# A change to a kernel

A Trainium2 kernel in Tile. Each change is traced through the code before it is run; then its result is given, and at the end why.

## The inputs

From the reference program:

~~~python
D_MODEL = 1024
BATCH = 1
SEQ = 256
DEPTH = 2
N_A_LAYERS = DEPTH // 2
N_B_LAYERS = DEPTH - N_A_LAYERS
EXPAND = 2
D_A = EXPAND * D_MODEL
POOL_WINDOWS = (2, 4, 8, 16)
N_POOL_GROUPS = len(POOL_WINDOWS)
POOL_GW = D_A // N_POOL_GROUPS
ATTN_PAIRS = ((128, 1), (512, 4), (2048, 16))
N_GROUPS = len(ATTN_PAIRS)
N_HEADS = 16
HEAD_DIM = D_MODEL // N_HEADS
D_B = N_HEADS * HEAD_DIM
BLK = 128
DN_ALPHA = (2 * DEPTH) ** 0.25
DN_BETA = (8 * DEPTH) ** -0.25
LN_EPS = 1e-5
NEG_INF = -1e30
GRID_W = 64
CTX_LEN = 256
HEAD_DIM_2 = 64
ROPE_THETA = 10000.0
ROPE_FREQS = HEAD_DIM_2 // 4
Q_BLOCK = 128
A_HEADS = 8
A_KV_HEADS = 2
B_HEADS = 4
B_V_DIM = 2 * HEAD_DIM_2
C_HEADS = 8
C_KV_HEADS = 2
C_WINDOW = 128
D_HEADS = 8
NA_ROWS = 8
NA_COLS = 16
EVEN_SPLITS = (A_HEADS * HEAD_DIM_2, A_KV_HEADS * HEAD_DIM_2, A_KV_HEADS * HEAD_DIM_2,
               2 * B_HEADS * HEAD_DIM_2, 2 * B_HEADS * HEAD_DIM_2, B_HEADS * B_V_DIM)
IN_WIDTH = sum(EVEN_SPLITS)
EPS = 1e-6
def setup_inputs(seed=0):
    out = dict(first_inputs(seed))
    for name, value in second_inputs(seed + 1).items():
        if name != "x":
            out[name + "_2"] = value
    return out
def setup_inputs(seed=0):
    import zlib
    import numpy as np
    out = dict(_drawn_inputs(seed))
    spreads = {}
    factors = {'scale_a': 3.795,
     'qk_norm_a_2': 8.0,
     'diff_subln_2': 6.116,
     'sink_c_2': 8.0,
     'rpb_d_2': 8.0}
    for name, (base, spread) in spreads.items():
        noise = np.random.default_rng([zlib.crc32(name.encode()), seed]).standard_normal(out[name].shape)
        drawn = base * np.exp(spread * noise) if base else spread * noise
        out[name] = __import__('jax').numpy.asarray(drawn.astype(out[name].dtype))
    for name, factor in factors.items():
        out[name] = (out[name] * factor).astype(out[name].dtype)
    return out
~~~

## The kernel

This version passes the check below. Parts that the changes do not touch are left out, as marked.

~~~python
import itertools
import numpy as np
import concourse.bass as bass
import concourse.tile as tile
from concourse import mybir
F32 = mybir.dt.float32
F32R = mybir.dt.float32r
AF = mybir.ActivationFunctionType
ALU = mybir.AluOpType
AX = mybir.AxisListType
PSUM = bass.MemoryType.PSUM
DRAM = bass.MemoryType.DRAM
ALPHA = 4.0 ** 0.25
DIL = ((128, 1), (512, 4), (2048, 16))
NEG = -1e30
LAM0 = 0.2
def host_constants():
    c = {}
    c["ident"] = np.eye(128, dtype=np.float32)
    t = np.arange(256)
    inv = np.stack([1.0 / np.minimum(t + 1, w) for w in (2, 4, 8, 16)]).astype(np.float32)
    c["inv_cnt"] = inv.reshape(1, 4, 256)
# ... lines 23 to 54 left out
def ahead(by):
    def deco(fn):
        def run(self, *a, **k):
            with self.tc.high_priority(by):
                return fn(self, *a, **k)
        return run
    return deco
class Kern:
    def __init__(self, tc, I, out, dbg=None):
        self.tc, self.nc, self.I, self.out = tc, tc.nc, I, out
        self.dbgo = dbg or {}
        self.clock = 0.0
        self.due = []
        self.sides = []
        self.budget = 0.0
        self.ratio = 0.0
        self.marks = set()
        self.mupto = 99
        self.nload = 0
        self.lo = "D"
    def dbg(self, name, ap):
        if name in self.dbgo:
            self.nc.gpsimd.dma_start(self.dbgo[name], ap)
    def defer(self, delay, fn):
        self.due.append((self.clock + delay, fn))
    def run_due(self, everything=False):
        while self.due and (everything or self.due[0][0] <= self.clock):
            _, fn = self.due.pop(0)
            fn()
    def tick(self, us):
        self.clock += us
        self.run_due()
        if self.sides:
            self.budget += us * self.ratio
            while self.budget > 0 and self.sides:
                self.step()
    def step(self):
        gen = self.sides.pop(0)
        try:
            self.budget -= next(gen)
            self.sides.append(gen)
        except StopIteration:
            pass
    def weave(self, gen, ratio, delay=0.0):
        if not self.sides:
            self.budget = 0.0
        self.sides.append(self.after_due(gen))
        self.ratio = ratio
        self.budget -= delay * ratio
    def after_due(self, gen):
        self.run_due(True)
        yield from gen
    def drain(self):
        while self.sides:
            self.step()
    def flush(self):
        self.run_due(True)
        self.drain()
    def stream(self, src):
        nc = self.nc
        k, c = src.shape[1], src.shape[2]
        n = k * c
        ws = self.wp.tile([128, 1024], F32, name="ws", tag="ws", bufs=4)
        nc.sync.dma_start(ws[:, :n].rearrange("p (k c) -> p k c", k=k), src)
        wh = self.wp.tile([128, 1024], F32R, name="wh", tag="wh", bufs=5)
        nc.scalar.copy(wh[:, :n], ws[:, :n])
        wl = self.wp.tile([128, 1024], F32R, name="wl", tag="wl", bufs=5)
        self.nload += 1
        if self.lo[self.nload % len(self.lo)] == "P":
            for i in range(0, n, 512):
                c = slice(i, i + 512)
                nc.gpsimd.tensor_tensor(wl[:, c], ws[:, c], wh[:, c].bitcast(F32), op=ALU.subtract)
        else:
            nc.vector.tensor_sub(wl[:, :n], ws[:, :n], wh[:, :n].bitcast(F32))
        return (wh[:, :n].rearrange("p (k c) -> p k c", k=k),
                wl[:, :n].rearrange("p (k c) -> p k c", k=k))
    def split(self, src, hi, lo):
        self.nc.scalar.copy(hi, src)
        self.nc.vector.tensor_sub(lo, src, hi.bitcast(F32))
    def fm(self, dt=F32R):
        return self.fmp.tile([128, 512], dt, name="fm", tag="fm")
    def fms(self, n, dt=F32R):
        return [self.fm(dt) for _ in range(n)]
    def ps(self, tag):
        return self.pp.tile([128, 512], F32, name="ps", tag="P", bufs=8)
    def t4(self):
        return self.tp.tile([128, 1024], F32, name="t4", tag="t4", bufs=2)
    def t2(self):
        return self.tp.tile([128, 512], F32, name="t2", tag="t2", bufs=5)
    def t1(self):
        return self.b2.tile([128, 256], F32, name="t1", tag="t1", bufs=4)
    def sm(self, n=8):
        return self.smp.tile([128, 8], F32, name="sm", tag="sm")[:, :n]
    def rstd(self, ss, scale, eps, extra=None):
        nc = self.nc
        n = ss.shape[-1]
        v = self.sm(n)
        if extra is None:
            nc.vector.tensor_scalar(v, ss, scale, eps, op0=ALU.mult, op1=ALU.add)
        else:
            nc.vector.tensor_scalar(v, ss, eps, extra, op0=ALU.add, op1=ALU.add)
        r = self.sm(n)
        with self.tc.high_priority(100):
            self.pow = nc.gpsimd.tensor_tensor(r, v, self.mhalf[:, :n], op=ALU.pow)
        return r
    def bcast_load(self, src):
        t = self.gbp.tile([128, 1024], F32, name="gb", tag="gb", bufs=2)
        self.nc.sync.dma_start(t, src.partition_broadcast(128))
        return t
    def mm3(self, ps, a, b, start, stop):
        nc = self.nc
        nc.tensor.matmul(ps, a[0], b[0], start=start, stop=False)
        nc.tensor.matmul(ps, a[0], b[1], start=False, stop=False)
        nc.tensor.matmul(ps, a[1], b[0], start=False, stop=stop)
# ... lines 169 to 197 left out
    def mods_loads(self, seq):
        nc = self.nc
        n = 0
        for l, run in seq:
            c0 = run[0] * 512
            for kt in range(8):
                rows = self.I["w_mod_2"][l, kt * 128:(kt + 1) * 128]
                tl = []
                for j in range(0, len(run), 2):
                    if n in self.mw:
                        t = self.b2.tile([128, 1024], F32, name="mw", tag="mw", bufs=2)
                        nc.sync.dma_start(t, rows[:, c0 + j * 512:c0 + j * 512 + 1024])
                        tl += [t[:, 0:512], t[:, 512:1024]]
                    else:
                        for m in (j, j + 1):
                            t = self.fm(F32)
                            nc.sync.dma_start(t, rows[:, c0 + m * 512:c0 + m * 512 + 512])
                            tl.append(t)
                n += 1
                self.mloaded = n
                yield tl
    def mfetch(self, n, upto=None):
        if upto is not None:
            self.mupto = upto
        for _ in range(n):
            if self.mloaded < self.mupto:
                self.mqueue.append(next(self.mload))
    def more(self, n):
        for _ in range(n):
            self.tick(next(self.M, 0.0))
    def mods(self, seq):
        nc, I = self.nc, self.I
        for l, run in seq:
            modc = self.modc[l]
            n = len(run)
            m = 32 * n
            c0 = run[0] * 512
            ps = self.ps("M")
            for kt in range(8):
                if not self.mqueue:
                    self.mqueue.append(next(self.mload))
                tl = self.mqueue.pop(0)
                for j in range(n):
                    nc.tensor.matmul(ps[32 * j:32 * j + 32, :], self.S[:, kt, :], tl[j],
                                     start=kt == 0, stop=kt == 7, tile_position=(0, 32 * j))
                self.mfetch(1)
                yield 0.94
            mr = self.fm(F32)
            nc.vector.tensor_copy(mr[:m], ps[:m])
            yield 0.0
            pt = self.ps("M")
            for k in range(4):
                nc.tensor.transpose(pt[:, k * 128:k * 128 + m], mr[:m, k * 128:(k + 1) * 128], self.ident[:m, :m])
            v = pt.rearrange("p (k j r) -> p r j k", k=4, j=4)[:, :, 0:n]
            bias = self.V2[:, l * 48 + run[0] * 4:l * 48 + (run[0] + n) * 4].rearrange("p (j k) -> p j k", j=n)
            for i in range(2):
                d = modc[:, i, run[0] * 4:(run[0] + n) * 4].rearrange("p (j k) -> p j k", j=n)
                nc.vector.tensor_add(d, v[:, i], bias)
            for which, cc, col, nrm in ((0, 2, 8, 0), (1, 8, 32, 2)):
                if cc in run:
                    for i in range(2):
                        nc.vector.scalar_tensor_tensor(self.ma[l][:, i, which], modc[:, i, col:col + 8], 1.0,
                                                       self.ncol(l, nrm), op0=ALU.add, op1=ALU.mult)
            for w, cc in ((0, 4), (1, 10)):
                if cc in run:
                    self.defer(6.0, lambda l=l, w=w, cc=cc: self.gate_rows(l, w, cc))
            yield 0.44
    def gate_rows(self, l, w, cc):
        nc = self.nc
        g = self.smp.tile([128, 16], F32, name="gc", tag="gc", bufs=1)
        c = 96 + l * 16 + w * 8
        nc.vector.tensor_mul(g.rearrange("p (i k) -> p i k", i=2), self.modc[l][:, :, cc * 4:cc * 4 + 8],
                             self.V2[:, c:c + 8].unsqueeze(1).to_broadcast([128, 2, 8]))
        ps = self.ps("M")
        nc.tensor.transpose(ps[:16, :128], g, self.ident)
        r = self.smp.tile([16, 128], F32, name="gr", tag="gr", bufs=1)
        nc.vector.tensor_copy(r, ps[:16, :128])
        nc.gpsimd.dma_start(self.gsc[l][w].rearrange("(r c) -> r c", c=128), r)
    def gate_tile(self, l, which, i):
        return self.bcast_load(self.gsc[l][which][i * 1024:i * 1024 + 1024])
    def ncol(self, l, n):
        o = {(0, 0): 32, (0, 2): 40, (1, 0): 48, (1, 2): 56}[(l, n)]
        return self.V[:, o:o + 8]
    def setup(self):
        nc, I = self.nc, self.I
        self.ident = self.cst.tile([128, 128], F32, name="ident")
        nc.sync.dma_start(self.ident, I["ident"])
        self.identr = self.cst.tile([128, 128], F32R, name="identr")
        nc.gpsimd.tensor_copy(self.identr, self.ident)
        self.xt = []
        for t in range(2):
            x = self.xtp.tile([128, 1024], F32, name="xt", tag="xt")
            nc.sync.dma_start(x, I["x"][0, t * 128:(t + 1) * 128])
            self.xt.append(x)
        rows = self.cst.tile([80, 128], F32, name="rows")
        r = 0
        for src in (I["scale_a"][0], I["ln_g"][0], I["ln_b"][0], I["norm_g_2"][0, 0], I["norm_g_2"][0, 2],
                    I["norm_g_2"][1, 0], I["norm_g_2"][1, 2], I["c_2"][0], I["c_ctx_2"]):
            n = src.shape[0] // 128
            nc.gpsimd.dma_start(rows[r:r + n], src.rearrange("(r c) -> r c", c=128))
            r += n
        rows2 = self.fm(F32)[:, 0:128]
        nc.gpsimd.dma_start(rows2[0:96], I["b_mod_2"].rearrange("l (r c) -> (l r) c", c=128))
        for l in range(2):
            for w in range(2):
                r = 96 + l * 16 + w * 8
                nc.gpsimd.dma_start(rows2[r:r + 8], I["norm_g_2"][l, 1 + 2 * w].rearrange("(r c) -> r c", c=128))
        self.mhalf = self.cst.tile([128, 8], F32, name="mhalf")
        nc.vector.memset(self.mhalf, -0.5)
        self.V = self.cst.tile([128, 80], F32, name="V")
        self.sch = self.cst.tile([128, 16], F32, name="sch")
        self.V2 = self.cst.tile([128, 128], F32, name="V2")
        self.S = self.cst.tile([128, 8, 32], F32, name="S")
        nc.vector.memset(self.S, 0.0)
        self.modc = [self.cst.tile([128, 2, 48], F32, name=f"modc{l}") for l in range(2)]
        self.ma = [self.cst.tile([128, 2, 2, 8], F32, name=f"ma{l}") for l in range(2)]
        self.gsc = [[self.dp.tile([2048], F32, name=f"gsc{l}{w}") for w in range(2)] for l in range(2)]
        def vectors():
            ps = self.ps("M")
            nc.tensor.transpose(ps[:, :80], rows, self.ident[:80, :80])
            nc.vector.tensor_copy(self.V, ps[:, :80])
            nc.vector.tensor_scalar_mul(self.sch, self.V[:, 0:16], 0.5)
            th = self.cst.tile([128, 16], F32, name="sth")
            cc = self.cst.tile([128, 16], F32, name="scc")
            nc.vector.tensor_scalar_mul(cc, self.V[:, 64:80], 0.5)
            nc.scalar.activation(th, self.V[:, 64:80], AF.Tanh, scale=0.5)
            for i in range(2):
                nc.vector.scalar_tensor_tensor(self.S[:, :, i], th[:, 8 * i:8 * i + 8], 1.0, cc[:, 8 * i:8 * i + 8],
                                               op0=ALU.add, op1=ALU.mult)
        def more_vectors():
            ps = self.ps("M")
            nc.tensor.transpose(ps[:, :128], rows2, self.ident)
            nc.vector.tensor_copy(self.V2, ps[:, :128])
        self.defer(3.0, vectors)
        self.defer(20.0, more_vectors)
    def tile_T(self, src, evac):
        pss = []
        for f4 in range(2):
            ps = self.ps("B")
            for f in range(4):
                c = (f4 * 4 + f) * 128
                self.nc.tensor.transpose(ps[:, f * 128:f * 128 + 128], src[:, c:c + 128], self.ident)
            pss.append(ps)
            if evac is not None:
                evac(f4, ps)
        return pss
    @staticmethod
    def by_residue(x, t=None):
        if t is None:
            return x.rearrange("p (c b a) -> p c b a", c=4, b=4)
        return x.rearrange("p (c b t a) -> p t a b c", c=4, b=4, t=2)[:, t]
# ... lines 349 to 368 left out
    def act256(hs, ls):
        def f(k):
            s = slice((k % 2) * 256, (k % 2) * 256 + 256)
            return hs[k // 2][:, s], ls[k // 2][:, s]
        return f
    @staticmethod
    def toks(act, t):
        return lambda k: tuple(x[:, t * 128:t * 128 + 128] for x in act(k))
    def layer_a(self):
        nc, I = self.nc, self.I
# ... lines 379 to 388 left out
        with self.tc.tile_pool(name="pa", bufs=1) as pa:
            inv = pa.tile([128, 4, 256], F32, name="inv")
            nc.gpsimd.dma_start(inv, I["inv_cnt"][0].partition_broadcast(128))
            NU = 4
            U = [pa.tile([128, 272], F32, name=f"u{i}") for i in range(NU)]
            W1 = [pa.tile([128, 272], F32, name=f"wa{i}") for i in range(2)]
            W2 = [pa.tile([128, 272], F32, name=f"wb{i}") for i in range(2)]
# ... lines 396 to 429 left out
            self.grp(pend, yh, yl)
        self.mfetch(4, 16)
        self.hh, self.hl = self.fms(4), self.fms(4)
        order = [g * 4 + i for g in (3, 2, 1, 0) for i in range(4)]
        ns, pw = self.out_norm(I["w_out_a"][0], order, self.act256(yh, yl), 0)
        def norm_T(t):
            self.tile_T(ns[t], self.hT_evac(self.act256(self.hh, self.hl), t, self.V[:, 16:24], self.V[:, 24:32], True))
            self.more((3, 1)[t])
        for t in range(2):
            norm_T(t)
# ... lines 440 to 443 left out
    def grp(self, p, yh, yl):
        nc, I = self.nc, self.I
        g, ph, pl, sgs = p
        act = self.act256(ph, pl)
        for fp in range(2):
            pss = self.up(I["w_grp_a"][0, g], fp * 256, act, 256, "BB", nk=4)
            for f in range(2):
                ft = g * 4 + fp * 2 + f
                s = slice(f * 256, f * 256 + 256)
                y = self.t1()
                nc.vector.scalar_tensor_tensor(y, pss[f], self.sch[:, ft:ft + 1], sgs[fp][:, s], op0=ALU.mult, op1=ALU.mult)
                self.split(y, yh[ft // 2][:, s], yl[ft // 2][:, s])
    def out_mm(self, w_src, order, act, lag, evac, before=None):
# ... lines 457 to 460 left out
        def mm(t, i, w, hfs=(0, 1)):
            a = self.toks(act, t)(order[i])
            for hf in hfs:
                self.mm3(pss[t][hf], a, tuple(x[:, 0, hf * 512:hf * 512 + 512] for x in w), i == 0, i == nk - 1)
            self.tick(0.65 * len(hfs))
# ... lines 466 to 481 left out
    def layer_norm(self, t, pss, gb=None):
        nc = self.nc
        r = self.t4()
        st = self.smp.tile([128, 2, 6], F32, name="st", tag="st")
# ... lines 486 to 505 left out
    def out_norm(self, w_src, order, act, l):
        nc, I = self.nc, self.I
        g = self.bcast_load(I["ln_g"][l])
        b = self.bcast_load(I["ln_b"][l])
        ns = []
        def ev(t, pss):
            ns.append(self.layer_norm(t, pss, (g, b) if l else None))
        self.out_mm(w_src, order, act, 4, ev)
        self.lng = (g, b)
        return ns, self.pow
    def layer_b(self):
# ... lines 517 to 544 left out
        with self.tc.tile_pool(name="pb", bufs=2) as pb:
            self.pb = pb
            self.dist = pb.tile([128, 2, 512], F32, name="dist", bufs=1)
            nc.gpsimd.dma_start(self.dist, I["dist"])
            for hp in range(8):
                kq = [[], []]
                for g in range(3):
# ... lines 552 to 563 left out
                    if hp < 5:
                        self.more(1)
                if hp == 5:
                    self.more(1)
                    self.mfetch(3, 24)
                self.drain()
                self.weave(self.attn1(hp, kq[1], kq[0], vt, mg[hp // 2][:, (hp % 2) * 256:(hp % 2) * 256 + 256]), 0.58)
            self.ratio = 0.6
            yh, yl = self.fms(4), self.fms(4)
# ... lines 573 to 586 left out
    def attn1(self, hp, q, k, vt, mg):
        nc = self.nc
        sbs = []
        for r in range(2):
            h = hp * 2 + r
            R = slice(64 * r, 64 * r + 64)
            sb = self.pb.tile([128, 2, 512], F32, name="sb")
            nm, ss, rs = self.sm(2), self.sm(2), self.sm(2)
            for qt in range(2):
                Q = slice(qt * 128, qt * 128 + 128)
# ... lines 597 to 635 left out
    def rms_tile(self, x):
        nc = self.nc
        n = self.t4()
        ss = self.sm(2)
        for hf in range(2):
            c = slice(hf * 512, hf * 512 + 512)
            nc.scalar.activation(n[:, c], x[hf], AF.Square, scale=1.0 / 32, accum_out=ss[:, hf:hf + 1])
        r = self.rstd(ss[:, 0:1], None, 1e-6, extra=ss[:, 1:2])
        for hf in range(2):
            c = slice(hf * 512, hf * 512 + 512)
            nc.vector.tensor_scalar_mul(n[:, c], x[hf], r)
        return n
    def norm_T(self, s, t, l, which, dst):
# ... lines 649 to 652 left out
        def f():
            g()
            g()
        def steps():
            ev = self.hT_evac(dst, t, a, b)
            pss = self.tile_T(n, None)
            yield
            for f4 in range(2):
                ev(f4, pss[f4])
            yield
        it = steps()
        g = lambda: next(it)
        f.half = g
        return f
    def rope(self, dst, src, nh, C, Sn):
        nc = self.nc
        a = self.t2()[:, :nh * 64]
        v = lambda x: x.rearrange("p (h d) -> p h d", h=nh)
        nc.vector.tensor_mul(v(a), v(src), C.unsqueeze(1).to_broadcast([128, nh, 64]))
        b = self.t2()[:, :nh * 64]
        w = lambda x: x.rearrange("p (h a f e) -> p h a f e", h=nh, a=2, f=2)
        s4 = Sn.rearrange("p (a f e) -> p a f e", a=2, f=2)
        for f in range(2):
# ... lines 676 to 693 left out
    def tables(self):
        nc, I, cst = self.nc, self.I, self.cst
        q = cst.tile([128, 128], F32, name="qkg")
# ... lines 697 to 700 left out
        for t in range(2):
            base = cst.tile([128, 128], F32, name=f"rope{t}")
# ... lines 703 to 705 left out
            for lst, g, nm in ((self.rq, self.gq, "q"), (self.rk, self.gk, "k")):
                tt = cst.tile([128, 128], F32, name=f"rope{nm}{t}")
                nc.gpsimd.tensor_tensor(tt[:, 0:64], C, g, op=ALU.mult)
                v = lambda x: x.rearrange("p (a f e) -> p a f e", a=2, f=2)
                for f in range(2):
                    nc.gpsimd.tensor_tensor(v(tt[:, 64:128])[:, :, f], v(Sn)[:, :, f], v(g)[:, :, 1 - f], op=ALU.mult)
                lst.append((tt[:, 0:64], tt[:, 64:128]))
        sub = cst.tile([128, 128], F32, name="subln")
# ... lines 714 to 725 left out
        self.lam = cst.tile([128, 1], F32, name="lam")
        nc.vector.tensor_scalar(self.lam, e[:, 0:1], e[:, 1:2], LAM0, op0=ALU.subtract, op1=ALU.add)
        self.cmask = cst.tile([128, 2, 128], F32, name="cmask")
        nc.sync.dma_start(self.cmask, I["cmask"])
        self.dm = cst.tile([128, 64], F32, name="dmask")
        nc.sync.dma_start(self.dm, I["dmask"])
        sk = cst.tile([128, 16], F32, name="sink")
# ... lines 733 to 735 left out
    def tmT(self, tms, nf, evac):
        nc = self.nc
        for f0 in range(0, nf, 2):
            m = min(2, nf - f0)
            ps = self.ps("B")
            for f in range(m):
                for t in range(2):
                    nc.tensor.transpose(ps[:, f * 256 + t * 128:f * 256 + t * 128 + 128],
                                        tms[t][:, (f0 + f) * 128:(f0 + f) * 128 + 128], self.ident)
            for f in range(m):
                evac(f0 + f, ps[:, f * 256:f * 256 + 256])
    def stack(self, n):
        q = self.t4().bitcast(F32R)
        v = q.rearrange("p (h s d) -> p h s d", h=8, s=2)
        self.split(n.rearrange("p (h d) -> p h d", h=8), v[:, :, 0], v[:, :, 1])
        return q
    def stackT(self, tms, dst):
        nc = self.nc
        for f in range(4):
            ps = self.ps("B")
            for r in range(2):
                for t in range(2):
                    nc.tensor.transpose(ps[:, r * 256 + t * 128:r * 256 + t * 128 + 128].bitcast(F32R),
                                        tms[t][:, (2 * f + r) * 128:(2 * f + r) * 128 + 128], self.identr)
            (nc.scalar.copy if f % 2 else nc.vector.tensor_copy)(dst[f], ps)
    def stack_q(self, p, scale):
        nc = self.nc
        q = self.fm()
        for r in range(2):
            R, O, c = slice(64 * r, 64 * r + 64), slice(64 - 64 * r, 128 - 64 * r), slice(r * 256, r * 256 + 256)
            nc.scalar.mul(q[R, c], p[R], scale)
            nc.vector.scalar_tensor_tensor(q[O, c], p[R], scale, q[R, c].bitcast(F32), op0=ALU.mult, op1=ALU.subtract)
        return q
    def stack_k(self, p):
        nc = self.nc
        kh, kl = self.fm(), self.fm()
        for r in range(2):
            R, O, c = slice(64 * r, 64 * r + 64), slice(64 - 64 * r, 128 - 64 * r), slice(r * 256, r * 256 + 256)
            nc.scalar.copy(kh[R, c], p[R])
            nc.vector.tensor_sub(kl[R, c], p[R], kh[R, c].bitcast(F32))
            for x in (kh, kl):
                nc.gpsimd.tensor_copy(x[O, c], x[R, c])
        return kh, kl
    def score2(self, ps, w, q, r, qt, k):
        c = slice(r * 256 + qt * 128, r * 256 + qt * 128 + 128)
        for i in range(2):
            self.nc.tensor.matmul(ps[:, :w], q[:, c], k[i][:, :w], start=i == 0, stop=i == 1)
    def split_T(self, dst, s):
        c = slice(s * 256, s * 256 + 256)
        return lambda f, ps: self.split(ps, dst[f][0][:, c], dst[f][1][:, c])
    def in_block(self, l, acts, c0, wd, sets, fin, before=None, ws=None):
        kk = 1024 // wd
# ... lines 788 to 791 left out
        before = dict(before or {})
# ... lines 793 to 809 left out
    def copy_T(self, dst, s):
        def f(ft, ps):
            (self.nc.scalar.copy if ft % 2 else self.nc.vector.tensor_copy)(dst[ft][:, s * 256:s * 256 + 256], ps)
        return f
    def soft(self, ps, n, sinkc=None, total=False):
# ... lines 815 to 819 left out
        e = self.b2.tile([128, 512], F32, name="e", tag="e", bufs=6)[:, :n]
# ... lines 821 to 832 left out
    def pT(self, e, nk, dst, qt):
        nc = self.nc
        ps = self.ps("B")
        for k in range(nk):
            nc.tensor.transpose(ps[:, k * 128:k * 128 + 128], e[:, k * 128:k * 128 + 128], self.ident)
        o = dst[:, :, qt * 128:qt * 128 + 128]
        nc.scalar.copy(o, ps[:, :nk * 128].rearrange("p (k q) -> p k q", k=nk))
    def attn_pairs(self, jobs, lag, mark=None, ready=lambda: True):
# ... lines 841 to 843 left out
        N = len(items)
        pv = []
        def do_pv(j):
            nk, score, v, vcol, dst, hook, sinks = jobs[j]
            o = self.ps("M")
            for k in range(nk):
                for r in range(2):
                    nc.tensor.matmul(o[64 * r:64 * r + 64, 0:256], v[k][:, vcol[r]:vcol[r] + 64], pts[j, r][:, k, :],
                                     start=k == 0, stop=k == nk - 1, tile_position=(0, 64 * r))
            self.split(o[:, :256], *dst())
        for n in range(N + lag + 1):
# ... lines 855 to 874 left out
            if 0 <= m < N:
                j, r, qt = items[m]
                nk = jobs[j][0]
                if qt == 0:
                    pts[j, r] = self.b2.tile([128, 4, 256], F32, name="pt", tag="pt", bufs=3)
# ... lines 880 to 883 left out
    def attn_diff(self, sets, qb, kb, v, osl, lag):
        nc = self.nc
        items = [(s, qt, j) for s in sets for qt in range(2) for j in range(4)]
        N = len(items)
# ... lines 888 to 890 left out
        def do_pv(m):
# ... lines 892 to 894 left out
                os_[s, qt] = self.ps("M")
# ... lines 896 to 900 left out
            if j == 3:
# ... lines 902 to 906 left out
                if qt == 1:
                    def fin(s=s):
                        self.tmT([obs[s, 0], obs[s, 1]], 4, lambda f, ps: self.split(ps, *osl(s)(4 + f)))
                        self.marks.add(("o", s))
                    fins.append((m + 5, fin))
        for n in range(N + lag + 2):
# ... lines 913 to 917 left out
            if n < N:
# ... lines 919 to 921 left out
                for m in range(2):
                    R = slice(64 * m, 64 * m + 64)
# ... lines 924 to 937 left out
            m = n - lag - 1
            if 0 <= m < N:
                do_pv(m)
                yield 0.22 * (2 + 2 * items[m][0])
            m = n - lag
            if 0 <= m < N:
                s, qt, j = items[m]
                nk = 2 + 2 * s
                pts[m] = self.t2().rearrange("p (k q) -> p k q", k=4)
                self.pT(st.pop(m), nk, pts[m][:, :nk], 0)
                yield nk * 0.11
    def residual(self, x, srcs, gb, out=None):
        nc = self.nc
        ss = self.sm(2)
        ts = [self.t2(), self.t2()]
        sq = self.t2()
        for hf in range(2):
            s = slice(hf * 512, hf * 512 + 512)
            nc.scalar.activation(sq, srcs[hf], AF.Square, scale=1.0 / 32, accum_out=ss[:, hf:hf + 1])
            nc.vector.tensor_mul(ts[hf], srcs[hf], gb[:, s])
        r = self.rstd(ss[:, 0:1], None, 1e-6, extra=ss[:, 1:2])
        for hf in range(2):
            nc.vector.scalar_tensor_tensor(x[hf], ts[hf], r, x[hf], op0=ALU.mult, op1=ALU.add)
            if out is not None:
                nc.sync.dma_start(out[:, hf * 512:hf * 512 + 512], x[hf])
    def joint_slots(self):
        return self.fms(8), self.fms(8)
    @staticmethod
    def half(joint, s):
        return lambda k: (joint[0][k][:, s * 256:s * 256 + 256], joint[1][k][:, s * 256:s * 256 + 256])
    def ctx_load(self, queue):
        tiles = [self.fms(2, F32) for _ in range(2)]
        for t in range(2):
            for hf in range(2):
                queue.dma_start(tiles[t][hf], self.I["ctx_2"][0, t * 128:(t + 1) * 128, hf * 512:hf * 512 + 512])
        return tiles
    def ctx_in(self):
        nc, I = self.nc, self.I
        self.X = {1: None, 0: self.ctx_load(nc.sync)}
        self.j0 = self.joint_slots()
        for t in range(2):
            self.defer(7.0 + 2 * t, self.norm_T(0, t, 0, 0, self.half(self.j0, 0)))
    def layer0(self):
        nc, I = self.nc, self.I
        self.X[1] = [(x[:, 0:512], x[:, 512:1024]) for x in self.xt]
        self.lo = "DP"
        acts = {s: self.half(self.j0, s) for s in (0, 1)}
        qa = [self.fms(4), self.fms(4)]
        ka = [self.fms(2) for _ in range(2)]
        va = self.fm(F32)
        qb = self.fms(4, F32)
        kb = self.fms(4, F32)
        vb = self.fms(4, F32)
        def raw(ps, scale=None):
            t = self.t2()[:, :ps.shape[-1]]
            if scale is None:
                nc.scalar.copy(t, ps)
            else:
                nc.scalar.mul(t, ps, scale)
            return t
        def fin_qa(s, pss):
            outs = []
            for t in range(2):
                n = self.t2()
                self.head_norm(n, pss[t], 8, 64)
                if s == 1:
                    self.rope(n, n, 8, *self.rq[t])
                else:
                    v = n.rearrange("p (h d) -> p h d", h=8)
                    nc.vector.tensor_mul(v, v, self.gq.unsqueeze(1).to_broadcast([128, 8, 64]))
                outs.append(self.stack(n))
            self.defer(10.0 if s else 8.0, lambda: self.stackT(outs, qa[s]))
        def fin_kv(s, pss):
            outs = []
            for t in range(2):
                nc.scalar.copy(va[:, (s * 2 + t) * 128:(s * 2 + t) * 128 + 128], pss[t][:, 128:256])
                n = self.t2()
                self.head_norm(n[:, 0:128], pss[t][:, 0:128], 2, 64)
                if s == 1:
                    self.rope(n[:, 0:128], n[:, 0:128], 2, *self.rk[t])
                else:
                    v = n[:, 0:128].rearrange("p (h d) -> p h d", h=2)
                    nc.vector.tensor_mul(v, v, self.gk.unsqueeze(1).to_broadcast([128, 2, 64]))
                self.dup(n)
                outs.append(n[:, 256:512])
            self.defer(8.0 if s else 5.0, lambda: self.tmT(outs, 2, self.split_T(ka, s)))
        def fin_b(dst, scale):
            def f(s, pss):
                outs = []
                for t in range(2):
                    n = raw(pss[t], scale)
                    if s == 1:
                        self.rope(n, n, 8, *self.rp[t])
                    outs.append(n)
                self.defer(6.0 if s else 2.0, lambda: self.tmT(outs, 4, self.copy_T(dst, s)))
            return f
        def fin_vb(s, pss):
            for t in range(2):
                (nc.scalar.copy if t else nc.vector.tensor_copy)(vb[s * 2 + t], pss[t])
        def x_in(t):
            f = self.norm_T(1, t, 0, 0, acts[1])
            def g():
                self.more((5, 3)[t])
                f()
            return g
        self.in_block(0, acts, 512, 256, (0, 1), fin_kv, {(1, t): x_in(t) for t in range(2)})
        for d in (4.0, 8.0):
            self.defer(d, lambda: self.more(1))
        self.lo = "DP"
        self.in_block(0, acts, 0, 512, (0, 1), fin_qa)
        self.lo = "D"
        o = {}
        def osl(s):
            c = slice(s * 256, s * 256 + 256)
            def f(k):
                if k not in o:
                    o[k] = (self.fm(), self.fm())
                return o[k][0][:, c], o[k][1][:, c]
            return f
        vav = [va[:, k * 128:k * 128 + 128] for k in range(4)]
        js = [(2 + 2 * s, lambda ps, r, qt, s=s, f=f: self.score2(ps, 256 + 256 * s, qa[s][f], r, qt, ka[f // 2]),
               vav, (f // 2 * 64, f // 2 * 64), lambda s=s, f=f: osl(s)(f), None, None)
              for f, s in ((0, 0), (1, 0), (0, 1), (1, 1), (2, 0), (3, 0), (2, 1), (3, 1))]
        self.weave(self.attn_pairs(js, 3, "a"), 0.85, 11.0)
        self.in_block(0, acts, 768, 512, (0, 1), fin_b(qb, 0.125))
        self.in_block(0, acts, 1280, 512, (0, 1), fin_b(kb, None))
        self.lo = "DP"
        wv = self.in_block(0, acts, 1792, 512, (0,), fin_vb)
        self.lo = "DDP"
        self.weave(self.attn_diff((0, 1), qb, kb, vb, osl, 2), 1.2)
        self.in_block(0, acts, 1792, 512, (1,), fin_vb, ws=wv)
        self.X[0] = self.ctx_load(nc.gpsimd)
        def fill(k):
            self.need_side(("o", 0) if k >= 4 else ("a", len(js) - 1))
        self.lo = "DDP"
        self.out_cols(0, osl, 0, fill)
        self.lo = "DP"
        self.j1 = self.joint_slots()
        for t in range(2):
            self.defer(11.0 + 2.0 * t, self.norm_T(0, t, 0, 1, self.half(self.j1, 0)))
        self.xT = []
        self.out_proj(0, osl, 1, lambda t: self.xT.append(self.norm_T(1, t, 0, 1, self.half(self.j1, 1))),
                      lambda k: self.need_side(("o", 1)) if k >= 4 else None)
        self.flush()
    def need_side(self, mark):
        while mark not in self.marks:
            self.step()
        return None
    def dup(self, n):
        v = n[:, 0:128].rearrange("p (h d) -> p h d", h=2)
        w = n[:, 256:512].rearrange("p (h r d) -> p h r d", h=2, r=2)
        for r in range(2):
            self.nc.gpsimd.tensor_copy(w[:, :, r], v)
    def out_cols(self, l, osl, s, fill):
        g = self.gate_tile(l, 0, 1 - s)
        pss = [[None, None], [None, None]]
        for k4, hf in ((0, 0), (0, 1), (4, 0), (4, 1)):
            src = self.I["w_out_2"][l, :, hf * 512:hf * 512 + 512].rearrange("(k p) c -> p k c", p=128)
            if k4 == 0:
                for t in range(2):
                    pss[t][hf] = self.ps("A")
            for k0 in (k4, k4 + 2):
                w = self.stream(src[:, k0:k0 + 2, :])
                fill(k0)
                for t in range(2):
                    for k in range(2):
                        a = self.toks(osl(s), t)(k0 + k)
                        self.mm3(pss[t][hf], a, tuple(x[:, k, :] for x in w), k0 + k == 0, k0 + k == 7)
                    self.tick(1.3)
            if k4 + hf == 4:
                for t in range(2):
                    c = self.fm(F32)
                    self.nc.scalar.copy(c, pss[t][0])
                    pss[t][0] = c
        for t in range(2):
            self.residual(self.X[s][t], pss[t], g)
    def out_proj(self, l, osl, s, then, before=None):
        g = []
        def ev(t, pss):
            if t == 0:
                g.append(self.gate_tile(l, 0, 1 - s))
            self.residual(self.X[s][t], pss, g[0])
            then(t)
        self.out_mm(self.I["w_out_2"][l], list(range(8)), osl(s), 4, ev, before)
    def mlp0(self):
        nc, I = self.nc, self.I
        joint = self.j1
        self.lo = "DP"
        ctx, x = slice(0, 256), slice(256, 512)
        xT = self.xT
        act = lambda k: (joint[0][k], joint[1][k])
        accs = [self.b2.tile([128, 1024], F32, name="acc", tag="acc", bufs=4) for _ in range(4)]
        def x_in():
            for f in xT:
                f()
        first = [(cols, fn, self.half(joint, s)) for s, cols, fn in ((0, ctx, None), (1, x, x_in))]
        for c in range(4):
            hh, hl = self.hidden(0, c, act, 512, first if c == 0 else None)
            if c == 0:
                self.lo = "D"
                self.mupto = 40
                self.weave(itertools.islice(self.M, 20), 0.06)
            for hf in range(2):
                pss = [self.ps("A") for _ in range(4)]
                src = I["w_mlp_out_2"][0, c * 1024:(c + 1) * 1024, hf * 512:hf * 512 + 512].rearrange("(k p) c -> p k c", p=128)
                last = c == 3 and hf == 1
                if last:
                    self.drain()
                    self.hs1 = {s: (self.fms(4), self.fms(4)) for s in (0, 1)}
                ws = []
                for k0 in range(0, 8, 2):
                    ws.append((k0, self.stream(src[:, k0:k0 + 2, :])))
                    if last and k0 < 6:
                        continue
                    for t in range(4):
                        for k0_, w in ws:
                            for k in range(2):
                                a = tuple(z[k0_ + k][:, t * 128:t * 128 + 128] for z in (hh, hl))
                                self.mm3(pss[t], a, tuple(z[:, k, :] for z in w), k0_ + k == 0, k0_ + k == 7)
                            self.tick(1.3)
                        if k0 == 6:
                            d = accs[t][:, hf * 512:hf * 512 + 512]
                            if c == 0:
                                nc.scalar.copy(d, pss[t])
                            else:
                                nc.vector.tensor_add(d, d, pss[t])
                            if last:
                                if t % 2 == 0:
                                    g = self.gate_tile(0, 1, 1 - t // 2)
                                a = accs[t]
                                self.residual(self.X[t // 2][t % 2], (a[:, 0:512], a[:, 512:1024]), g)
                                f = self.norm_T(t // 2, t % 2, 1, 0, self.act256(*self.hs1[t // 2]))
                                if t < 2:
                                    self.defer(9.0, f)
                                else:
                                    self.xT[t - 2] = f
                    ws = []
        self.flush()
    def hidden(self, l, c, act, ntok, first=None):
        nc = self.nc
        n = 8 if ntok == 512 else 4
        hh, hl = self.fms(n), self.fms(n)
        ft = 0
        while ft < 8:
            if first is not None and ft == 0:
                pss = self.up(self.I["w_mlp_in_2"][l], c * 1024, act, ntok, "BBBBB", parts=first)
            else:
                pss = self.up(self.I["w_mlp_in_2"][l], c * 1024 + ft * 128, act, ntok, "BB"[:8 - ft])
            for p in pss:
                if ntok == 512:
                    dh, dl = hh[ft], hl[ft]
                    r, q = self.t2(), self.t2()
                else:
                    s = slice((ft % 2) * 256, (ft % 2) * 256 + 256)
                    dh, dl = hh[ft // 2][:, s], hl[ft // 2][:, s]
                    r, q = self.t1(), self.t1()
                ft += 1
                nc.scalar.activation(r, p, AF.Relu)
                nc.vector.scalar_tensor_tensor(q, p, 0.0, r, op0=ALU.max, op1=ALU.mult)
                self.split(q, dh, dl)
        return hh, hl
    def mlp1(self):
        nc, I = self.nc, self.I
        act = self.act1
        self.lo = "D"
        for f in self.xT:
            f.half()
        pss = [[self.ps("A") for _ in range(2)] for _ in range(2)]
        both = [(t, hf) for t in range(2) for hf in range(2)]
        for c in range(4):
            hh, hl = self.hidden(1, c, act, 256)
            ha = self.act256(hh, hl)
            def mm(t, hf, k, w):
                kt = c * 8 + k
                self.mm3(pss[t][hf], self.toks(ha, t)(k), tuple(z[:, 0, hf * 512:hf * 512 + 512] for z in w),
                         kt == 0, kt == 31)
                self.tick(0.65)
            late = []
            for k in range(8):
                kt = c * 8 + k
                w = self.stream(I["w_mlp_out_2"][1, kt * 128:(kt + 1) * 128].rearrange("(k p) c -> p k c", p=128))
                if kt < 28:
                    for t, hf in both:
                        mm(t, hf, k, w)
                else:
                    late.append((k, w))
        g = self.gate_tile(1, 1, 0)
        for t, hf in both:
            for k, w in late:
                mm(t, hf, k, w)
            if hf == 1:
                self.residual(self.X[1][t], pss[t], g, self.out[0, t * 128:(t + 1) * 128])
    def bias_tiles(self):
        nc = self.nc
        T = self.T = [self.fm(F32)[:, 0:384] for _ in range(8)]
        for half in range(2):
            d0 = 5 - half
            for h in range(8):
                off = (h * 15 + d0) * 31 + 15
                src = self.toep[off:off + 64 * (self.toepW - 1)].rearrange("(q w) -> q w", w=self.toepW - 1)
                src = bass.AP(tensor=src.tensor, offset=src.offset, ap=[list(src.ap[0]), [31, 6], [1, 64]])
                nc.sync.dma_start(T[h][64 * half:64 * half + 64].rearrange("p (i c) -> p i c", i=6), src)
        for h in range(8):
            v = T[h].rearrange("p (i c) -> p i c", i=6)
            nc.gpsimd.tensor_tensor(v, v, self.dm.unsqueeze(1).to_broadcast([128, 6, 64]), op=ALU.add)
    def toeplitz(self):
        n = 8 * 15 * 31
        W = self.toepW = n + 64
        self.toep = self.dp.tile([64 * W + 4096], F32, name="toep")
        flat = self.I["rpb_d_2"][0].rearrange("h a b -> (h a b)")
        self.nc.gpsimd.dma_start(self.toep[0:64 * W].rearrange("(q w) -> q w", w=W)[:, 0:n], flat.partition_broadcast(64))
    def layer1(self):
        nc, I = self.nc, self.I
        acts = {s: self.act256(*self.hs1[s]) for s in (0, 1)}
        self.lo = "DP"
        vd = self.fms(4, F32)
        kc = [self.fms(2) for _ in range(2)]
        vc = self.fm(F32)
        qc = self.fms(4)
        def raw(ps, scale=None):
            t = self.t2()[:, :ps.shape[-1]]
            if scale is None:
                nc.scalar.copy(t, ps)
            else:
                nc.scalar.mul(t, ps, scale)
            return t
        def fin_qc(s, pss):
            outs = []
            for t in range(2):
                n = raw(pss[t], 0.125)
                self.rope(n, n, 8, *self.rp[t])
                outs.append(self.stack(n))
            self.defer(5.0, lambda: self.stackT(outs, qc))
        def fin_kv(s, pss):
            outs = []
            for t in range(2):
                nc.scalar.copy(vc[:, (s * 2 + t) * 128:(s * 2 + t) * 128 + 128], pss[t][:, 128:256])
                n = self.t2()
                nc.vector.tensor_copy(n[:, 0:128], pss[t][:, 0:128])
                if s == 1:
                    self.rope(n[:, 0:128], n[:, 0:128], 2, *self.rp[t])
                self.dup(n)
                outs.append(n[:, 256:512])
            self.defer(4.0, lambda: self.tmT(outs, 2, self.split_T(kc, s)))
        def fin_vd(s, pss):
            for t in range(2):
                (nc.scalar.copy if t else nc.vector.tensor_copy)(vd[s * 2 + t], pss[t])
        self.in_block(1, acts, 1792, 512, (0,), fin_vd)
        self.in_block(1, acts, 512, 256, (0, 1), fin_kv, {(1, t): self.xT[t] for t in range(2)})
        self.in_block(1, acts, 0, 512, (1,), fin_qc)
        qd = [(self.fm(), self.fm()) for _ in range(2)]
        oh, ol = self.fms(4), self.fms(4)
        oact = self.act256(oh, ol)
        vcv = [vc[:, k * 128:k * 128 + 128] for k in range(4)]
        jc, jd = [], []
        for f in range(4):
            kv = f // 2
            def hook(r, qt, ps):
                c = 384 if qt == 0 else 256
                nc.vector.tensor_add(ps[:, c:c + 128], ps[:, c:c + 128], self.cmask[:, qt])
            sinks = [(self.sink[:, 2 * f + r:2 * f + r + 1], self.sink[:, 8 + 2 * f + r:9 + 2 * f + r]) for r in range(2)]
            jc.append((4, lambda ps, r, qt, f=f: self.score2(ps, 512, qc[f], r, qt, kc[f // 2]), vcv, (kv * 64, kv * 64),
                       lambda f=f: oact(f), hook, sinks))
            def hook2(r, qt, ps, f=f):
                i0 = 2 - 2 * qt
                nc.vector.tensor_add(ps[:, 256:512], ps[:, 256:512], self.T[2 * f + r][:, i0 * 64:i0 * 64 + 256])
            def score(ps, r, qt, f=f):
                R = slice(64 * r, 64 * r + 64)
                c = (f % 2) * 256 + qt * 128
                self.mm3(ps, tuple(x[R, c:c + 128] for x in qd[f // 2]), tuple(x[R, :] for x in kd[f]), True, True)
            jd.append((4, score, vd, (f * 128, f * 128 + 64), lambda f=f: oact(4 + f), hook2, None))
        self.weave(self.attn_pairs(jc, 3, "c"), 0.75, 6.0)
        kd = [(self.fm(), self.fm()) for _ in range(4)]
        pss = self.up(I["w_in_2"][1], 1280, None, 512, "BBBB",
                      parts=((slice(0, 256), None, acts[0]), (slice(256, 512), None, acts[1])))
        for f in range(4):
            self.split(pss[f], *kd[f])
        self.bias_tiles()
        for f in range(2):
            pss = self.up(I["w_in_2"][1], 768 + f * 256, acts[1], 256, "BB")
            for r in range(2):
                hi, lo = (x[:, r * 256:r * 256 + 256] for x in qd[f])
                nc.scalar.mul(hi, pss[r], 0.125)
                nc.vector.scalar_tensor_tensor(lo, pss[r], 0.125, hi.bitcast(F32), op0=ALU.mult, op1=ALU.subtract)
        self.weave(self.attn_pairs(jd, 3, "d", lambda: "vd" in self.marks), 0.8, 1.0)
        self.in_block(1, acts, 1792, 512, (1,), fin_vd)
        self.marks.add("vd")
        self.mfetch(3, 48)
        self.ratio = 1.4
        hs = (self.fms(4), self.fms(4))
        self.act1 = self.act256(*hs)
        self.xT = []
        def before(k):
            self.need_side(("c", k) if k < 4 else ("d", k - 4))
        self.out_proj(1, lambda s: oact, 1, lambda t: self.xT.append(self.norm_T(1, t, 1, 1, self.act1)), before)
        self.flush()
        self.more(8)
        self.xT[0].half()
        self.more(1)
        self.xT[1].half()
        self.more(1)
    def run(self, stage=9):
        tc, nc, I = self.tc, self.nc, self.I
        from contextlib import ExitStack
        with ExitStack() as es:
            P = lambda name, bufs, **k: es.enter_context(tc.tile_pool(name=name, bufs=bufs, **k))
            es.enter_context(tc.manual_schedule(engines={mybir.EngineType.PE}))
            self.cst = P("cst", 1)
            self.wp = P("wp", 4)
            self.xtp = P("xt", 2)
            self.gbp = P("gb", 2)
            self.smp = P("sm", 16)
            self.tp = P("tp", 2)
            self.fmp = P("fm", 40)
            self.pp = P("pp", 1, space=PSUM)
            self.dp = P("dp", 1, space=DRAM)
            def phase(name, fn):
                with tc.tile_pool(name="ph" + name, bufs=2) as self.b2:
                    fn()
            def block1():
                self.setup()
                seq = [(l, [c, c + 1, c + 2, c + 3]) for l, cs in ((0, (0, 8, 4)), (1, (0, 4, 8))) for c in cs]
                self.mqueue, self.mload, self.M = [], self.mods_loads(seq), self.mods(seq)
                self.mw = [*range(3, 16), *range(24, 40)]
                self.mloaded = 0
                self.layer_a()
                if stage >= 2:
                    self.toeplitz()
                    self.layer_b()
                    self.ctx_in()
                    self.out_norm(I["w_out_b"][0], list(range(8)), self.y2, 1)
                    self.flush()
            phase("b1", block1)
            if stage < 3:
                return
            phase("m0", self.layer0)
            phase("f0", self.mlp0)
            if stage < 4:
                return
            phase("m1", self.layer1)
            phase("f1", self.mlp1)
def kernel(**inputs):
    import concourse.bacc as _bacc
    from concourse.bass_utils import run_bass_kernel_spmd as _run
    nc = _bacc.Bacc("TRN2", target_bir_lowering=False, num_devices=1)
    arrays, I = {}, {}
    host = {k: np.ascontiguousarray(v) for k, v in inputs.items()}
    host.update(host_constants())
    for name, a in host.items():
        arrays[f"in_{name}_dram"] = a
        I[name] = nc.dram_tensor(f"in_{name}_dram", a.shape, mybir.dt.from_np(a.dtype), kind="ExternalInput").ap()
    o = nc.dram_tensor("out_0_dram", (1, 256, 1024), F32, kind="ExternalOutput").ap()
    with tile.TileContext(nc) as tc:
        Kern(tc, I, o).run()
    r = _run(nc, [arrays], core_ids=[0])
    return r.results[0]["out_0_dram"]
~~~

## The check

Each version is built for the chip and then run in the instruction-level simulator with its race detector on. The run must end, and the outputs must be finite and agree with the reference within bounds. A version can fail by a data race, a semaphore race, a deadlock, NaN or inf, wrong values, a read of memory that it has not written, or a refusal by the build. The simulator fills memory that was never written with NaN and refuses most reads of bytes that still belong to an earlier tile. Tile gives a tile its slot at its first write; tiles of one tag take their slots in the order in which the code first writes them, while other ready work may be reordered; a deadlock over slots is found when the kernel is built.

## Change 1, to the kernel above

~~~diff
--- before.py
+++ after.py
@@ -1135,8 +1135,8 @@
             hh, hl = self.hidden(0, c, act, 512, first if c == 0 else None)
             if c == 0:
                 self.lo = "D"
-                self.mupto = 40
-                self.weave(itertools.islice(self.M, 20), 0.06)
+                self.mupto = 35
+                self.weave(itertools.islice(self.M, 15), 0.0450)
             for hf in range(2):
                 pss = [self.ps("A") for _ in range(4)]
                 src = I["w_mlp_out_2"][0, c * 1024:(c + 1) * 1024, hf * 512:hf * 512 + 512].rearrange("(k p) c -> p k c", p=128)
@@ -1144,6 +1144,7 @@
                 if last:
                     self.drain()
                     self.hs1 = {s: (self.fms(4), self.fms(4)) for s in (0, 1)}
+                    self.mfetch(1, 40)
                 ws = []
                 for k0 in range(0, 8, 2):
                     ws.append((k0, self.stream(src[:, k0:k0 + 2, :])))
@@ -1250,6 +1251,9 @@
         nc, I = self.nc, self.I
         acts = {s: self.act256(*self.hs1[s]) for s in (0, 1)}
         self.lo = "DP"
+        self.more(1)
+        for d in (2.0, 4.0, 7.0, 9.0):
+            self.defer(d, lambda: self.more(1))
         vd = self.fms(4, F32)
         kc = [self.fms(2) for _ in range(2)]
         vc = self.fm(F32)
@@ -1358,7 +1362,7 @@
                 self.setup()
                 seq = [(l, [c, c + 1, c + 2, c + 3]) for l, cs in ((0, (0, 8, 4)), (1, (0, 4, 8))) for c in cs]
                 self.mqueue, self.mload, self.M = [], self.mods_loads(seq), self.mods(seq)
-                self.mw = [*range(3, 16), *range(24, 40)]
+                self.mw = [*range(3, 16), *range(24, 35)]
                 self.mloaded = 0
                 self.layer_a()
                 if stage >= 2:
~~~

### Trace

1. The hunks, in order:
- mlp0, c == 0: `mupto` 40 to 35, the islice 20 to 15, the ratio 0.06 to 0.0450. This sets how many steps of `self.M` and which `w_mod_2` loads fall in phase f0.
- mlp0, `last`: `mfetch(1, 40)` adds one load after `drain()` and the `hs1` allocation.
- layer1: `more(1)` plus four deferred `more(1)`. These touch the held "P" PSUM tile, fm tiles and `modc[1]`.
- block1: `mw` loses indices 35 to 39, which move from tag `mw` (`b2`, 2 slots) to `fm` (40 slots).

2. Where does M stand on entering mlp0? One `seq` entry gives 8 + 1 + 1 = 10 yields and 8 loads. The printed calls are 3 + 1 in layer_a, 5 × 3 + 1 in layer_b, and 5 + 3 + 1 + 1 in layer0, or 30 steps. Entries 0 to 2 are finished, `mloaded` = 24 and the queue is empty under `mupto` 24. The old tail, 20 + 10, gives exactly 60, so the unprinted lines appear to add none.

3. Loads in f0. Entry 3, kt 0: the queue is empty, so load 24 is made and popped, and `mfetch(1)` makes 25. At kt 7, 31 is popped and 32 fetched. Entry 4, kt 0 pops 32 and fetches 33; kt 1 pops 33 and fetches 34, so `mloaded` = 35. kt 2 pops 34, and 35 < 35 is false. The 15 steps also include kt 3 and kt 4. Is there a missing load? `if not self.mqueue: self.mqueue.append(next(self.mload))` ignores `mupto`, so 35 and 36 are loaded on demand. Neither is in `mw`, so each takes four fm tiles. They lack prefetch, which costs time only.

4. Does an `mw` tile outlive phase f0's `b2`? The last one is 34, popped at kt 2 inside f0. `mfetch(1, 40)` makes 37 from `fmp`, opened in `run`. The crossing tiles are thus in a pool that stays open.

5. fm slots at load 35. Step cost before kt 3 is 7.96 + 2.82 = 10.78, and 10.78 / 0.045 is about 240 of clock, probably in `hidden` of c = 3 (`up` is unprinted). Worst case there: joint 16, `X[0]` 4, hidden(3) 16, load 35 4, total 40. The older hidden tiles are released by matmuls earlier in the PE order, and load 35's tiles are read by the kt 3 matmuls immediately following. Exactly 40 fits. Load 36 comes when 35's readers are already issued, so the two need not coexist.

6. fm slots at `last`: hidden(3) 16, `X[0]` 4, load 37 4, `hs1[0]` 8 is 32; even `hs1[1]` gives 40. Joint has had its last reader in `hidden`. Allocating `hs1` earlier than load 37 takes no slot, since its first write comes later.

7. layer1. `more(1)` is kt 5: it pops 37 and fetches 38 since 37 < 40. The deferred steps are kt 6 (pop 38, fetch 39), kt 7 (pop 39, no fetch), the `mr` copy, and the transposes with the adds. M is at 50 and `mloaded` at 40, as before at this point. Loads 40 to 42 follow from `mfetch(3, 48)`, and the final 8 + 1 + 1 finish entry 5. fm use early is at most `hs1` 16, two vd, vc, kc 4, qc 4, plus 8 for loads: 35.

8. PSUM. Entry 4's `ps` now stays open over the f0/m1 boundary. It comes from `self.pp`, opened in `run`, so no other pool's tile gets the bank. At the end of f0: 4 accumulators, this one and 2 from `tile_T`, 7 of 8; a second `tile_T` waits only for evacuations of finished banks. Do the four column groups clear one another at kt 0? By the Trainium skill's PSUM page, the clear covers a bank only in the quadrants written, and each `32 * j` group is its own quadrant; kt 5 to 7 use `start=False` in an untouched bank.

9. Can deferred `more(1)` re-enter a running generator? `self.tick(next(self.M, 0.0))` finishes `next` before the nested tick, and M's body never ticks. The f0 side was drained, so M is in no side either. The islice stops at 15 without consuming a sixteenth step.

10. Are `modc[1]` readers served? Norms feeding `hs1` need the layer 1 scale and shift of chunks 0 to 3, entry 3, completed before `drain()` returns. Entry 4 holds chunks 4 to 7: the gate for layer1's `out_proj` and the shift for its second norm. Its `gate_rows` is deferred by 6.0, and `after_due` runs `run_due(True)` at the first step of the attn_pairs weave, long before `gate_tile(1, 0, ...)`. `in_block` and `norm_T` are partly left out.

11. Weighing: every load keeps its order and its kt, and no reader moves ahead of its writer. The riskiest new access is load 35 into fm at a full count of 40, closed by the kt 3 matmuls that read `tl[j]` directly after it. The unprinted bank use of `in_block` beside the held M bank is the remaining doubt. The forecast is a pass.

Verdict before the run: it passes the check (chance of passing: 87 in 100).

### Result

The version passed the check.

## Why change 1 passed

A near version produced NaN or inf:

~~~text
NonfiniteError: gsc10_123 has 131072 nan elements, 100%
~~~

From that version to this one:

~~~diff
--- before.py
+++ after.py
@@ -1253,5 +1253,5 @@
         self.lo = "DP"
         self.more(1)
-        for d in (4.0, 6.0):
+        for d in (2.0, 4.0, 7.0, 9.0):
             self.defer(d, lambda: self.more(1))
         vd = self.fms(4, F32)
~~~

The easiest place to break is the count of `self.M` steps before layer 1's first gate is read. Each `mods` entry yields 10 times: eight for `kt`, one after the `mr` copy, one after the transposes and adds. Only before that last yield does `self.defer(6.0, ... self.gate_rows(l, w, cc))` run for chunk 4, and `gate_rows` alone writes `self.gsc[1][0]`.

The count is 30 steps before `mlp0`, 15 in the islice, one `self.more(1)` in `layer1` and four from `for d in (2.0, 4.0, 7.0, 9.0)`: 50, exactly the end of entry 4. The deferred `gate_rows` is run by `run_due`, at the latest when `after_due` empties the deferred list at the first step of the `attn_pairs` weave, before `out_proj` reaches `gate_tile(1, 0, 0)`.

The near version had `(4.0, 6.0)`: 48 steps, stopping after the eighth `kt`. Nothing had deferred `gate_rows` for layer 1, so `bcast_load` read DRAM never written. The message fits: `gsc10_123`, 131072 NaN elements, which is 128 partitions times 1024 values, 100%. The rule comes from the code's own count and the check's NaN fill of unwritten memory. The later ten steps would have ended at 58, so the gate read in `mlp1` would have been missing too; not run.

On a chip. No chip run of this version is shown, and a pass in the simulator leaves that open.

The trace in hindsight. The forecast was right. Steps 2, 7 and 10 decided it: 30 + 15 + 5 = 50, then `run_due(True)` ahead of `gate_tile(1, 0, ...)`. One number in step 7 is false: `mfetch(1, 40)` has already made load 37, so `mloaded` is 38 and the test at kt 5 is 38 < 40, not 37 < 40; the fetch of load 38 happens either way. The near run confirms that this count carries the result, since two steps fewer gave NaN; step 11 nevertheless named load 35 as the riskiest access. Step 5's "probably in `hidden` of c = 3" was a guess, because `up` is unprinted, and step 2's "unprinted lines appear to add none" was inferred from the total of 60. Step 11's doubt about banks in the left-out `in_block` is settled by the build.

To carry over. When steps of a shared generator are moved between phases, recount them up to each consumer: the yield that produces or defers the consumer's write must be reached before the read, because a shortfall here raises no wait and reads unwritten DRAM.
